# A change to a kernel

A Trainium2 kernel in raw Bass. Each change is traced through the code before it is run; then its result is given, and at the end why.

## The inputs

From the reference program:

~~~python
D_MODEL = 1024
BATCH = 1
SEQ = 256
DEPTH = 1
NORM_EPS = 1e-6
N_BRANCHES = 4
BRANCH_WIDTH = 512
D_FF = 4 * D_MODEL
Q_BLOCK = 128
DN_HEADS = 4
DN_HEAD_DIM = 128
DN_CONV = 4
DN_CHUNK = 64
MLA_HEADS = 4
MLA_Q_RANK = 256
MLA_KV_RANK = 128
MLA_NOPE = 128
MLA_ROPE = 64
MLA_V = 128
MLA_QK_DIM = MLA_NOPE + MLA_ROPE
ROPE_THETA = 10000.0
SG_GROUPS = 4
SG_GROUP_DIM = 128
SG_CHUNK = 128
FOX_HEADS = 4
FOX_HEAD_DIM = 128
IN_SPLITS = (
    3 * DN_HEADS * DN_HEAD_DIM,
    DN_HEADS * DN_HEAD_DIM,
    DN_HEADS,
    DN_HEADS,
    MLA_Q_RANK,
    MLA_KV_RANK,
    MLA_ROPE,
    SG_GROUPS * SG_GROUP_DIM,
    SG_GROUPS * SG_GROUP_DIM,
    3 * FOX_HEADS * FOX_HEAD_DIM,
    FOX_HEADS,
    N_BRANCHES * D_MODEL,
)
D_IN = sum(IN_SPLITS)
DEPTH_2 = 2
PLE_DIM = 256
N_EVEN = (DEPTH_2 + 1) // 2
N_ODD = DEPTH_2 // 2
SSD_HEADS = 16
SSD_HEAD_DIM = 64
SSD_INNER = SSD_HEADS * SSD_HEAD_DIM
SSD_GROUPS = 2
SSD_HPG = SSD_HEADS // SSD_GROUPS
SSD_STATE = 128
def setup_inputs(seed=0):
    out = dict(first_inputs(seed))
    for name, value in second_inputs(seed + 1).items():
        if name != "x":
            out[name + "_2"] = value
    return out
def setup_inputs(seed=0):
    import zlib
    import numpy as np
    out = dict(_drawn_inputs(seed))
    spreads = {}
    factors = {'mla_q_norm_g': 5.233,
     'mla_kv_norm_g': 3.37,
     'mla_qk_q_g': 5.053,
     'mla_qk_k_g': 5.242,
     'fox_q_norm_g': 4.035,
     'fox_k_norm_g': 4.323,
     'ssd_conv_b_2': 8.0,
     'ssd_d_2': 47.886,
     'ssd_norm_w_2': 200.0,
     'b_qkv_2': 8.0,
     'attn_sinks_2': 8.0,
     'b_o_2': 5.099,
     'b_ple_gate_2': 8.0,
     'dn_a_log': 32.6,
     'sg_v_norm_g': 3.476,
     'dn_dt_bias': 8.0,
     'dn_out_norm_g': 3.189}
    for name, (base, spread) in spreads.items():
        noise = np.random.default_rng([zlib.crc32(name.encode()), seed]).standard_normal(out[name].shape)
        drawn = base * np.exp(spread * noise) if base else spread * noise
        out[name] = jnp.asarray(drawn.astype(out[name].dtype))
    for name, factor in factors.items():
        out[name] = (out[name] * factor).astype(out[name].dtype)
    return out
~~~

## The kernel

This version passes the check below. Parts that the changes do not touch are left out, as marked.

~~~python
from contextlib import ExitStack
import numpy as np
import concourse.bass as bass
from concourse import mybir
F32 = mybir.dt.float32
F32R = mybir.dt.float32r
I32 = mybir.dt.int32
ACT = mybir.ActivationFunctionType
ALU = mybir.AluOpType
AX_X = mybir.AxisListType.X
P = 128
TOK = 256
NT = TOK // P
D = 1024
# ... lines 15 to 19 left out
W = 512
# ... lines 21 to 27 left out
SSD_H, SSD_D, SSD_N, SSD_G = 16, 64, 128, 2
# ... lines 29 to 41 left out
AHEAD = SPLIT - 1
# ... lines 43 to 90 left out
    for part, k0 in (("a", KD), ("b", 0)):
# ... lines 92 to 125 left out
    plan, at = {}, 0
# ... lines 127 to 156 left out
    at, cols = 0, []
# ... lines 158 to 170 left out
    out, at = {}, 0
# ... lines 172 to 175 left out
def build(nc, a, out):
# ... lines 177 to 183 left out
    with ctx:
# ... lines 185 to 192 left out
        XThi = sb("XThi", [P, KD, TOK], F32R)
        XTlo = sb("XTlo", [P, KD, TOK], F32R)
# ... lines 195 to 210 left out
        def con(name):
            at, n = C[name]
            return ct[:, at:at + n]
        ident = con("ident")
        ones = con("ones")
# ... lines 216 to 294 left out
        dtv = sb("dtv", [P, NT, SSD_H])
        da = sb("da", [P, NT, SSD_H])
        ea2 = sb("ea2", [P, SSD_H])
        acs = sb("acs", [P, 3, SSD_H])
        eac = sb("eac", [P, 2, SSD_H])
# ... lines 300 to 303 left out
        xdt = sb("xdt", [P, NT, D], where=m3a)
# ... lines 305 to 313 left out
        zz = sb("zz", [P, NT, D], where=m3)
        yd = sb("yd", [P, NT, D], where=m3)
        bmt = sb("bmt", [P, 2 * P], where=m3)
        cbm = sb("cbm", [P, 4, P], where=m3)
        em = sb("em", [P, 4, 4, P], where=m3)
        xe = sb("xe", [P, D], where=m3)
        hst = sb("hst", [P, D], where=m3)
        m3b = ExitStack()
        xbcT = sb("xbcT", [P, 12, TOK], where=m3b)
# ... lines 323 to 358 left out
        pm = ctx.enter_context(nc.psum_tensor("pm", [P, 4, BANK], F32))
# ... lines 360 to 367 left out
        S = {n: sem(n) for n in names}
# ... lines 369 to 378 left out
        def begun(name, n):
            return chunks[name][1] + n
# ... lines 381 to 440 left out
        def _(act):
            seq = [0]
            def link(ins):
                seq[0] += 1
                ins.then_inc(S["act_seq"], 1)
                act.wait_ge(S["act_seq"], seq[0])
            def fn(out_, in_, func, **k):
                return nc.scalar.activation(out_, in_, func, **k)
# ... lines 449 to 451 left out
            def high_halves(until):
                while split[0] < min(until, len(units)):
                    u = split[0]
                    w, k, nk, c0, width = units[u]
                    act.wait_ge(s_raw[u % RAW], 16 * arrived[u])
                    if u >= SPLIT:
                        act.wait_ge(S["w_used"], u - SPLIT + 1)
                    fn(whi[:, u % SPLIT, 0:nk, 0:width], raw[:, u % RAW, 0:nk, 0:width],
                       ACT.Copy).then_inc(S["w_hi"], 1)
                    split[0] += 1
# ... lines 462 to 468 left out
            def turn(name, hi, gain=None, first=0, stop=None):
                g0, n, nf = turns[name]
                for g in range(first, n if stop is None else stop):
# ... lines 472 to 474 left out
                    if gain is None:
                        fn(hi[:, 2 * g:2 * g + k, :], bank, ACT.Copy).then_inc(S["t_hi"], 1)
# ... lines 477 to 480 left out
            def turn_tile(name, hi, t):
                g0 = turns[name][0]
                for h in range(2):
# ... lines 484 to 486 left out
                    fn(hi[:, 4 * h:4 * h + 4, t * P:(t + 1) * P], bank, ACT.Copy).then_inc(S["t_hi"], 1)
# ... lines 488 to 504 left out
            fn(colA[:], pm[:, 0, 0:n_a], ACT.Copy)
            fn(colB[:], pm[:, 0, P:P + n_b], ACT.Copy).then_inc(S["cols"], 1)
# ... lines 507 to 527 left out
            fn(abc[:], accT("abc")[:, :, 0:ABC], ACT.Copy).then_inc(evac_at("abc")[0], 1)
# ... lines 529 to 536 left out
            sums = pm[:].rearrange("p a b -> p (a b)")
            link(fn(sums, sums, ACT.Ln, bias=eps6))
            logs()
            fn(sums, sums, ACT.Exp, scale=-0.5).then_inc(S["dn_rn"], 1)
            leave("z", zs[:], ACT.Silu)
            high_halves(begun("fq", 2) + AHEAD)
# ... lines 543 to 547 left out
            for j in range(2):
                fn(by_tile(d_br[diag(j)]), own(2, j), ACT.Copy)
# ... lines 550 to 553 left out
            high_halves(begun("fk", 3) + AHEAD)
            leave("fk", fx[:, :, W:2 * W])
            for s in range(6):
                for hf in range(2):
                    act.wait_ge(S["dn_t1"], 2 * s + hf + 1)
                    cols = slice(hf * TOK, (hf + 1) * TOK)
                    fn((d_t1 if s else d_x)[:, cols], pm[:, 2 * hf, 0:TOK], ACT.Copy).then_inc(S["dn_t1c"], 1)
# ... lines 561 to 565 left out
            fn(d_u, pm[:, 0:2, :].rearrange("p a b -> p (a b)"), ACT.Copy)
            fn(d_w.rearrange("p (k j s) -> p j k s", j=2, s=64), pm[:, 2:4, :].rearrange("p j (k s) -> p j k s", s=64), ACT.Copy).then_inc(S["dn_uws"], 1)
# ... lines 568 to 590 left out
            for t in range(NT):
                fn(abc[:, t, 8:8 + MLA_QR], abc[:, t, 8:8 + MLA_QR], ACT.Copy, scale=rs1[:, 24 + 2 * t:25 + 2 * t])
                last = fn(abc[:, t, 8 + MLA_QR:8 + 3 * P], abc[:, t, 8 + MLA_QR:8 + 3 * P], ACT.Copy,
                          scale=rs1[:, 25 + 2 * t:26 + 2 * t])
            last.then_inc(S["m_cn"], 1)
            high_halves(begun("gate0_0", 2) + AHEAD)
# ... lines 597 to 606 left out
            high_halves(begun("gate0_1", 3) + AHEAD)
# ... lines 608 to 615 left out
            fn(BRhi[:, branch_tiles(2), :].rearrange("p a b -> p (a b)"),
               pm[:, 0:2, :].rearrange("p a b -> p (a b)"), ACT.Copy).then_inc(S["s_hi"], 1)
# ... lines 618 to 624 left out
            for j in range(2):
                ready(f"ukv{j}")
                view = accT(f"ukv{j}").rearrange("p t (h d) -> p t h d", h=2)
                fn(mq[:, 1, :, 2 * j:2 * j + 2, 0:NOPE], view[:, :, :, 0:NOPE], ACT.Copy)
                fn(mv[:].rearrange("p t (h d) -> p t h d", h=4)[:, :, 2 * j:2 * j + 2, :],
                   view[:, :, :, NOPE:NOPE + P], ACT.Copy).then_inc(evac_at(f"ukv{j}")[0], 1)
# ... lines 631 to 633 left out
            for i in range(2):
                act.wait_ge(S["m_ss"], i + 1)
                rstd(rs[:, 8 * i:8 * i + 8], ss[:, 8 * i:8 * i + 8], QK, eps6).then_inc(S["m_rn"], 1)
                if i == 0:
                    squared(1)
                    high_halves(begun("gate2_0", 3) + AHEAD)
            gate(2, 0)
            high_halves(begun("br2_0", 0) + AHEAD)
            act.wait_ge(S["m_tn"], 1)
            fn(mT[:].rearrange("p a b -> p (a b)"), pm[:].rearrange("p a b -> p (a b)"), ACT.Copy)\
# ... lines 644 to 646 left out
            fn(mR[:].rearrange("p a b -> p (a b)"), pm[0:ROPE].rearrange("p a b -> p (a b)"), ACT.Copy)\
                .then_inc(S["m_trc"], 1)
            high_halves(begun("br2_0", 2) + AHEAD)
            act.wait_ge(S["f_t"], 1)
            for i in range(2):
                last = fn(fT[:, 4 * i:4 * i + 4, :].rearrange("p a b -> p (a b)"),
                          pm[:, 2 * i:2 * i + 2, :].rearrange("p a b -> p (a b)"), ACT.Copy,
                          scale=acol(("fox_q_norm_g", "fox_k_norm_g")[i]))
            last.then_inc(S["f_tc"], 1)
            high_halves(begun("br2_1", 1) + AHEAD)
# ... lines 657 to 666 left out
            def probabilities1(st):
                act.wait_ge(S["a_pt"], st + 1)
                fn(pT[:, st % 2], scores(st), ACT.Copy).then_inc(S["a_ptc"], 1)
            def outputs1(st):
                act.wait_ge(S["a_o"], st + 1)
                fn(heads_tiles(BRhi, st), pm[:, 2 * (st % 2), :], ACT.Copy).then_inc(S["a_hi"], 1)
            exponentials1(0)
            high_halves(begun("br2_1", 2) + AHEAD)
# ... lines 675 to 678 left out
            high_halves(begun("gate1_0", 1) + AHEAD)
            outputs1(1)
            high_halves(begun("gate1_0", 2) + AHEAD)
            exponentials1(2)
            high_halves(begun("gate1_0", 3) + AHEAD)
# ... lines 684 to 694 left out
            high_halves(begun("wo0", 1) + AHEAD)
# ... lines 696 to 709 left out
            fn(rb[:], pm[:, 0, 0:TOK], ACT.Copy).then_inc(S["r_rowc"], 1)
            for c in range(DFF // W):
# ... lines 712 to 716 left out
                fn(FFhi[:, 4 * c:4 * c + 4, :], f1s[:], ACT.Copy).then_inc(S["f1_hi"], 1)
# ... lines 718 to 725 left out
            def silu2(j):
                act.wait_ge(*evac_at(f"xbc{j}"))
                fn(xbcT[:, 4 * j:4 * j + 4, :], xbcT[:, 4 * j:4 * j + 4, :], ACT.Silu).then_inc(S["silu2"], 1)
# ... lines 729 to 731 left out
            silu2(1)
            high_halves(landed("dt") + AHEAD)
            logs()
            fn(ea2[:], headv("ssd_a_log"), ACT.Exp)
            act.wait_ge(S["dt_in"], 1)
            fn(sp_y[:], sp_y[:], ACT.Exp, scale=-1.0).then_inc(S["dt_e"], 1)
            high_halves(begun("xbc2", 2) + AHEAD)
            act.wait_ge(S["dt_done"], 1)
            fn(zz[:, :, 0:ZA], accT("dt")[:, :, SSD_H:], ACT.Silu).then_inc(evac_at("dt")[0], 1)
            high_halves(landed("xbc2") + AHEAD)
# ... lines 742 to 757 stand in the diff
                act.wait_ge(S["b_e0"], hb + 1)
                row = pm[:, row_bank(hb), :]
                fn(row, row, ACT.Exp).then_inc(S["b_e"], 1)
                if hb == 1:
                    leave("mz1", zz[:, :, ZA + ZB:D], ACT.Silu)
                    logs()
                if hb in (1, 4, 7):
                    high_halves(begun("sc0", (1, 4, 7).index(hb)) + AHEAD)
                if hb in (4, 6):
                    squares(hb // 2 - 2)
# ... lines 768 to 770 left out
            for c in range(2):
# ... lines 772 to 774 left out
                fn(BYhi[:, 8 + 4 * c:12 + 4 * c, :], accF(f"sb{c}"), ACT.Copy).then_inc(S["c_hi"], 1)
# ... lines 776 to 786 left out
            def feed_forward(i):
# ... lines 788 to 797 left out
                for c in range(-(-DFF2 // W)):
# ... lines 799 to 805 left out
                    fn(Hhi[:, 4 * c:4 * c + nf, :], fh[:, 0:nf, :], ACT.Copy).then_inc(S["h_hi"], 1)
# ... lines 807 to 815 left out
                def sigmoid(part, view):
                    act.wait_ge(S["g_x"], 2 * i + part + 1)
# ... lines 818 to 834 left out
            high_halves(begun("aq0", 2) + AHEAD)
# ... lines 836 to 848 left out
            for kv in range(AKV):
                here, there = 64 * (kv % 2), 64 * (1 - kv % 2)
                last = fn(akd[there:there + 64, kv, :], akr[here:here + 64, kv // 2, :], ACT.Copy)
# ... lines 852 to 862 left out
            def probabilities(st):
                act.wait_ge(S["a_pt"], st + 5)
                fn(wPT2[:, st % 2], scores(st), ACT.Copy).then_inc(S["a_ptc"], 1)
            def outputs(st):
                act.wait_ge(S["a_o"], st + 5)
                fn(AThi[:, st, :], pm[:, 2 * (st % 2), 0:TOK], ACT.Copy).then_inc(S["a_hi"], 1)
# ... lines 869 to 883 left out
        def _(v):
            seq = [0]
            V = nc.vector
            def link(ins):
                seq[0] += 1
                ins.then_inc(S["dve_seq"], 1)
                v.wait_ge(S["dve_seq"], seq[0])
# ... lines 891 to 905 left out
            def turn_tile(name, hi, lo, t):
                g0 = turns[name][0]
                for h in range(2):
# ... lines 909 to 911 left out
                    part = slice(4 * h, 4 * h + 4), slice(t * P, (t + 1) * P)
                    V.tensor_tensor(lo[:, part[0], part[1]], bank, hi[:, part[0], part[1]].bitcast(F32),
# ... lines 914 to 916 left out
            def variance(out_, sums, n, eps):
                return V.tensor_scalar(out_, sums, 1.0 / n, eps, ALU.mult, ALU.add)
# ... lines 919 to 922 left out
            def refine_columns(first, n):
                cols = [slice(c, c + 1) for c in range(first, first + n)]
# ... lines 925 to 966 left out
            for t in range(NT):
                last = V.tensor_scalar(ang_0[:, t], con("freq"), posf[:, t:t + 1], None, ALU.mult)
# ... lines 969 to 986 left out
            for j, name in enumerate(("dq", "dk", "dv")):
# ... lines 988 to 999 left out
                if j == 0:
                    v.wait_ge(S["s_wt"], 1)
                    V.tensor_tensor(swT[:], pm[:, 3, :].rearrange("p (g t) -> p g t", g=4),
                                    con("tri").unsqueeze(1).to_broadcast([P, 4, P]), ALU.mult)
# ... lines 1004 to 1032 left out
            sums = pm[:, 0, 0:16].rearrange("p (k h) -> p k h", h=4)
            V.tensor_copy(ncs[:], pm[:, 0, 16:24].rearrange("p (t h) -> p t h", t=NT))
            link(V.tensor_copy(gcs[:, 0:2, :], sums[:, 0:2, :]))
            V.tensor_tensor(gcs[:, 2:4, :], sums[:, 2:4, :], gcs[:, 0:2, :], ALU.subtract).then_inc(S["dn_gcs"], 1)
# ... lines 1037 to 1063 left out
            def level_mask(s):
                V.tensor_tensor(by_tile(d_mls[s % 2]), by_tile(d_lt),
                                con(f"lvl{s}").unsqueeze(1).to_broadcast([P, 8, 64]), ALU.mult).then_inc(S["dn_ml"], 1)
            level_mask(0)
            v.wait_ge(S["dn_ml"], 1)
            V.tensor_tensor(by_tile(d_y), con("identc").unsqueeze(1).to_broadcast([P, 8, 64]), by_tile(d_mls[0]),
# ... lines 1070 to 1074 left out
            for s in range(2, 6):
                for hf in range(2):
                    half = slice(hf * TOK, (hf + 1) * TOK)
                    v.wait_ge(S["dn_pq"], 2 * (s - 2) + hf + 1)
                    V.tensor_tensor(d_x[:, half], d_x[:, half], pm[:, 2 * hf + 1, 0:TOK], ALU.subtract)\
                        .then_inc(S["dn_xn"], 1)
                    V.tensor_tensor(d_y[:, half], d_y[:, half], pm[:, 2 * hf, 0:TOK], ALU.subtract)\
# ... lines 1082 to 1089 left out
            for hf in range(2):
                half = slice(hf * TOK, (hf + 1) * TOK)
                v.wait_ge(S["dn_pq"], 8 + hf + 1)
                V.tensor_tensor(d_y[:, half], d_y[:, half], pm[:, 2 * hf, 0:TOK], ALU.subtract).then_inc(S["dn_y"], 1)
# ... lines 1094 to 1159 left out
            for g in range(4):
                half = pm[:, g // 2, (g % 2) * TOK:(g % 2 + 1) * TOK].rearrange("p (n t) -> p n t", n=NT)
                last = V.scalar_tensor_tensor(out=half, in0=half, scalar=acol("sg_v_norm_g", g),
# ... lines 1163 to 1168 left out
            for h in range(4):
                row = pm[:, 2 + h // 2, (h % 2) * TOK:(h % 2) * TOK + TOK]
                V.scalar_tensor_tensor(out=fD[:, h, 0:P], in0=row[:, 0:P], scalar=ncs[:, 0, h:h + 1],
                                       in1=con("causal0"), op0=ALU.subtract, op1=ALU.add)
# ... lines 1173 to 1284 left out
            def per_head(col):
                return col.unsqueeze(col.ndim).to_broadcast(list(col.shape) + [SSD_D])
            def by_head(ap):
                return ap.rearrange("p (h d) -> p h d", d=SSD_D)
            for j in range(3):
                v.wait_ge(S["w_used"], landed(f"xbc{j}"))
                for back in range(4):
                    for f in range(4 * j, 4 * j + 4):
                        w, x = bcol("ssd_conv_w", 12 * (3 - back) + f), accF(f"xbc{j}")[:, f % 4, 0:TOK - back]
                        if back == 0:
                            last = V.tensor_scalar(xbcT[:, f, :], x, w, bcol("ssd_conv_b", f), ALU.mult, ALU.add)
                        else:
                            last = V.scalar_tensor_tensor(out=xbcT[:, f, back:], in0=x, scalar=w,
                                                          in1=xbcT[:, f, back:], op0=ALU.mult, op1=ALU.add)
# ... lines 1299 to 1301 left out
                if j == 1:
                    turn("p0", PThi, PTlo)
                    v.wait_ge(S["w_used"], landed("dt"))
                    gd = accT("dt")[:, :, 0:SSD_H]
                    link(V.tensor_tensor(gd, gd, headv("ssd_dt_bias").unsqueeze(1).to_broadcast([P, NT, SSD_H]),
# ... lines 1307 to 1311 left out
                    for t in range(NT):
                        V.tensor_tensor(by_head(yd[:, t, :]),
                                        by_head(pm[:, 2 * t:2 * t + 2, :].rearrange("p a b -> p (a b)")),
                                        per_head(headv("ssd_d")), ALU.mult)
                    v.wait_ge(S["dt_e"], 1)
                    softplus = softplus_tail(logit[:], sp_y[:], SSD_H,
                                             acc[:, chunks["dt"][0] % 2, 0, SSD_H + ZA:BANK], 0, 32)
                    V.tensor_copy(dtv[:], softplus)
                    V.scalar_tensor_tensor(out=da[:], in0=softplus, scalar=-1.0,
                                           in1=ea2[:].unsqueeze(1).to_broadcast([P, NT, SSD_H]),
                                           op0=ALU.mult, op1=ALU.mult).then_inc(S["dt_done"], 1)
            v.wait_ge(S["dt_done"], 1)
            for t in range(NT):
# ... lines 1325 to 1338 stand in the diff
            link(V.tensor_tensor(by_head(off), by_head(off), per_head(eac[:, 0, :]), ALU.mult))
            V.tensor_tensor(yd[:, 1, :], off, yd[:, 1, :], ALU.add).then_inc(S["s_yod"], 1)
            def short_input(c):
                v.wait_ge(S["w_used"], landed(f"sh{c}"))
                v.wait_ge(*evac_at(f"sc{c}"))
                gated = accF(f"sh{c}")
                link(V.tensor_tensor(gated, gated, scc[:], ALU.mult))
                for back in range(3):
                    for f in range(4):
                        w = bcol("sc_conv_w", 8 * (2 - back) + 4 * c + f)
                        x = gated[:, f, 0:TOK - back]
# ... lines 1350 to 1367 left out
            def decays(hb):
                c, first = hb // 4, 8 * (hb // 2 % 2) + 4 * (hb % 2)
                v.wait_ge(S["b_row"], hb + 1)
                for r in range(4):
                    row = pm[:, row_bank(hb), r * P:(r + 1) * P]
                    last = V.scalar_tensor_tensor(out=row, in0=row, scalar=acs[:, c, first + r:first + r + 1],
                                                  in1=con("strict"), op0=ALU.subtract, op1=ALU.mult)
                last.then_inc(S["b_e0"], 1)
            def products(hb):
                v.wait_ge(S["b_e"], hb + 1)
                if hb >= 4:
                    v.wait_ge(S["b_y"], hb - 3)
# ... lines 1380 to 1393 stand in the diff
            for hb in range(8):
# ... lines 1395 to 1402 stand in the diff
            refine_columns(0, 4)
            y4 = yd[:].rearrange("p t (g d) -> p (t g) d", g=2)
            for k in range(4):
                last = V.tensor_scalar(y4[:, k, :], y4[:, k, :], rs[:, k:k + 1], None, ALU.mult)
            last.then_inc(S["y_n"], 1)
            short_output(0)
            short_input(1)
            short_output(1)
            turn("y", BYhi[:, 0:8, :], BYlo[:, 0:8, :], lambda f: bcol("ssd_norm_w", f))
            def staged(turned, t, c):
# ... lines 1413 to 1424 left out
            def normed(n, at, turned, t):
# ... lines 1426 to 1435 left out
                for c in range(2):
                    cols = slice(c * W, (c + 1) * W)
# ... lines 1438 to 1461 left out
            def feed_forward(i):
# ... lines 1463 to 1477 left out
                def gate(part, c, t, whole=True):
                    cols = slice(c * W, (c + 1) * W)
# ... lines 1480 to 1484 left out
                    v.wait_ge(S["g_s"], 2 * i + part + 1)
# ... lines 1486 to 1489 left out
                    v.wait_ge(S["x_end"], 2 * i + part + 1)
                    if whole:
                        V.engine_nop().then_inc(evac_at(name)[0], 1)
                both = slice(0, NT)
# ... lines 1494 to 1499 left out
                else:
                    v.wait_ge(S["t_half"], 5)
                    gate(1, 1, slice(0, 1), False)
                    v.wait_ge(S["w_used"], landed("pg1_1"))
                    gate(2, 1, slice(1, 2))
# ... lines 1505 to 1548 left out
        def _(pe):
            T = nc.tensor
            def turn(name, src, first=0, stop=None):
                g0, n, nf = turns[name]
                for g in range(first, n if stop is None else stop):
                    if g0 + g >= 4:
                        pe.wait_ge(S["t_lo"], g0 + g - 3)
                    for f in range(min(2, nf - 2 * g)):
                        for t in range(NT):
                            k = 2 * g + f
                            last = T.transpose(pm[:, (g0 + g) % 4, f * TOK + t * P:f * TOK + (t + 1) * P],
                                               src[:, t, k * P:(k + 1) * P], ident)
                    last.then_inc(S["t_pe"], 1)
            def turn_tile(name, n, t):
                for h in range(2):
                    g = turns[name][0] + 2 * t + h
                    pe.wait_ge(S["xh"], 4 * n + 2 * t + h + 1)
                    for f in range(4):
                        k = 4 * h + f
                        last = T.transpose(pm[:, g % 4, f * P:(f + 1) * P], X[:, t, k * P:(k + 1) * P], ident)
# ... lines 1569 to 1576 left out
            def unit_T(name, u, hi, lo, t):
                n, first, _, kt, width, _, _ = chunks[name]
                s, tok = u % SPLIT, slice(t * P, (t + 1) * P)
# ... lines 1580 to 1587 left out
            def tiles_apart(name, hi, lo, half, between=None, apart=APART):
# ... lines 1589 to 1591 left out
                for t in range(NT):
# ... lines 1593 to 1598 left out
                    if t == 0 and half:
# ... lines 1600 to 1602 left out
            def product(name, hi, lo, start=0, stop=None, ready=None):
# ... lines 1604 to 1607 left out
                for u in range(first + start, end if stop is None else first + stop):
# ... lines 1609 to 1612 left out
                    for i in range(units[u][2]):
# ... lines 1614 to 1616 left out
                        if mode == "T":
                            for t in range(NT):
                                tok = slice(t * P, (t + 1) * P)
# ... lines 1620 to 1623 left out
                        else:
                            for f in range(width // P):
                                o = acc[:, n % 2, f // 2, (f % 2) * TOK:(f % 2 + 1) * TOK]
                                fs = slice(f * P, (f + 1) * P)
# ... lines 1628 to 1633 left out
            def mm(o, lhs, rhs, start=True, stop=True, **k):
                return T.matmul(o, lhs, rhs, start=start, stop=stop, **k)
# ... lines 1636 to 1638 left out
            T.transpose(pm[:, 3, 0:P], ident, ident).then_inc(S["eye"], 1)
            pe.wait_ge(S["r_in"], 32)
            T.transpose(pm[:, 0, 0:n_a], rowsA[0:n_a, :], ident[0:n_a, 0:n_a])
            T.transpose(pm[:, 0, P:P + n_b], rowsB[0:n_b, :], ident[0:n_b, 0:n_b]).then_inc(S["cols"], 1)
# ... lines 1643 to 1654 left out
            for g in range(4):
                last = T.transpose(pm[:, 3, g * P:(g + 1) * P], sw[:, g, :], ident)
# ... lines 1657 to 1659 left out
            def from_x(name, start=0, stop=None):
                product(name, XThi, XTlo, start, stop)
# ... lines 1662 to 1673 left out
            mm(pm[:, 0, 20:24], con("tri"), nlf[:, 1, :], start=False).then_inc(S["dn_gc"], 1)
# ... lines 1675 to 1697 left out
            for i in range(0, 1024, P):
                T.transpose(flat(i), kT[:, i:i + P], ident)
                last = T.transpose(flat(2 * BANK + i), d_v[:, i:i + P], ident)
            last.then_inc(S["dn_kv"], 1)
            from_x("fk", 3, 4)
            from_x("fv", 0, 1)
            pe.wait_ge(S["dn_vb"], 1)
            pe.wait_ge(S["dn_y1"], 1)
            def blocks(hf, bank, lhs, rhs):
                for k in range(4):
                    for j in range(2):
                        at = slice(hf * TOK + 64 * k, hf * TOK + 64 * k + 64)
                        moving = ident[diag(j), diag(j)] if rhs is None else rhs[diag(j), at]
                        last = mm(pm[diag(j), 2 * hf + bank, 64 * k:64 * k + 64], lhs[diag(j), at], moving)
# ... lines 1712 to 1714 left out
            from_x("fv", 1, 2)
            for s in range(1, 6):
# ... lines 1717 to 1728 left out
                from_x(*(("fv", s + 1, s + 2) if s < 3 else ("sv", s - 3, s - 2)))
            pe.wait_ge(S["dn_y"], 3)
            for i in range(8):
                at, cols = slice(64 * i, 64 * i + 64), slice(P * i, P * i + P)
                for j in range(2):
                    mm(flat(P * i)[diag(j)], d_y[diag(j), at], d_vb[diag(j), cols])
            for i in range(8):
                for j in range(2):
                    last = mm(pm[:, 2 + j, 64 * i:64 * i + 64], d_kbe[diag(j), P * i:P * i + P],
                              d_y[diag(j), 64 * i:64 * i + 64])
            last.then_inc(S["dn_uw"], 1)
            from_x("sv", 3, 4)
            from_x("su", 0, 1)
            for n in range(4):
                t, r = n // 2, 64 * (n % 2)
                rows = slice(r, r + 64)
# ... lines 1745 to 1747 left out
                if n:
                    pe.wait_ge(S["sc_s"], n)
                    for h in range(4):
                        last = mm(pm[rows, 0, h * P:(h + 1) * P], d_w[:, tile(h) + r:tile(h) + r + 64],
                                  d_s[:, h * P:(h + 1) * P])
                    last.then_inc(S["sc_ws"], 1)
                    from_x(*(("su", 2, 3), ("gate0_0", 0, 1), ("gate0_0", 2, 3))[n - 1])
                    for h in range(4):
                        mm(o_bank[:, h * P:(h + 1) * P], qT[:, tile(h) + r:tile(h) + r + 64],
                           d_s[:, h * P:(h + 1) * P], start=h == 0, stop=False, skip_group_check=True)
                pe.wait_ge(S["sc_vn"], n + 1)
                for h in range(4):
                    i = tile(h)
                    last = mm(o_bank[:, h * P:(h + 1) * P], d_at[rows, i // 2:i // 2 + 64], d_vn[rows, i:i + P],
                              start=n == 0 and h == 0, stop=True, skip_group_check=True)
                    if n < 3:
                        last = mm(pm[:, 3, h * P:(h + 1) * P], d_kdec[rows, i:i + P], d_vn[rows, i:i + P])
                last.then_inc(S["sc_su"], 1)
                from_x(*(("su", 1, 2), ("su", 3, 4), ("gate0_0", 1, 2), ("gate0_0", 3, 4))[n])
            from_x("gate0_1", 0, 3)
# ... lines 1768 to 1771 left out
            from_x("gate0_1", 3, 4)
            def half(name, hi, lo, u, i):
                n, first, _, kt, width, mode, _ = chunks[name]
                if u == 0 and i == 0:
                    enter(name)
                if i == 0:
                    pe.wait_ge(S["w_lo"], first + u + 1)
                at, k = (first + u) % SPLIT, UK * u + i
                wh, wl = whi[:, at, i, 0:width], wlo[:, at, i, 0:width]
                if mode == "F":
                    for f in range(width // P):
                        o = acc[:, n % 2, f // 2, (f % 2) * TOK:(f % 2 + 1) * TOK]
                        fs = slice(f * P, (f + 1) * P)
                        T.matmul(o, wh[:, fs], hi[:, k, :], start=k == 0 and f % 2 == 0, stop=False,
                                 skip_group_check=True)
                        T.matmul(o, wh[:, fs], lo[:, k, :], start=False, stop=False, skip_group_check=True)
                        last = T.matmul(o, wl[:, fs], hi[:, k, :], start=False, stop=k == kt - 1,
                                        skip_group_check=True)
                else:
                    for t in range(NT):
                        tok = slice(t * P, (t + 1) * P)
                        o = acc[:, n % 2, t, 0:width]
                        T.matmul(o, hi[:, k, tok], wh, start=k == 0 and name not in CONTINUED, stop=False)
                        T.matmul(o, hi[:, k, tok], wl, start=False, stop=False)
                        last = T.matmul(o, lo[:, k, tok], wh, start=False, stop=k == kt - 1 and name not in PARTIAL)
                if i == 1:
                    last.then_inc(S["w_used"], 1)
# ... lines 1799 to 1801 left out
            def score1(st):
# ... lines 1803 to 1806 left out
                for j in range(2):
                    h = 2 * (st % 2) + j
                    for t in range(NT):
                        o = scores(st)[:, j, P * t:P * t + P * (t + 1)]
                        n = P * (t + 1)
                        if st < 2:
                            mm(o, mT[:, h, t * P:(t + 1) * P], mT[:, 4 + h, 0:n], stop=False)
                            last = mm(o, mR[:, h, t * P:(t + 1) * P], mR[:, 4 + h, 0:n], start=False)
                        else:
                            last = mm(o, fT[:, h, t * P:(t + 1) * P], fT[:, 4 + h, 0:n])
                last.then_inc(S["a_sc"], 1)
            def transposed1(st):
                pe.wait_ge(S["a_p"], st + 1)
                for j in range(2):
                    for k in range(3):
                        last = T.transpose(scores(st)[:, j, k * P:(k + 1) * P],
                                           pS[:, st % 2, j, k * P:(k + 1) * P], ident)
                last.then_inc(S["a_pt"], 1)
            def mixed1(st):
                pe.wait_ge(S["a_ptc"], st + 1)
                for j in range(2):
# ... lines 1828 to 1831 left out
                    mm(o, values[0], pt[:, 0:2 * P], stop=False)
                    last = mm(o[:, P:TOK], values[1], pt[:, 2 * P:3 * P], start=False)
# ... lines 1834 to 1836 left out
            for g in range(4):
                for n in range(NT):
                    last = mm(pm[:, g // 2, (g % 2) * TOK + n * P:(g % 2) * TOK + (n + 1) * P],
# ... lines 1840 to 1842 left out
            for h in range(4):
                row = pm[:, 2 + h // 2, (h % 2) * TOK:(h % 2 + 1) * TOK]
                mm(row, nlf[:, 0, h:h + 1].to_broadcast([P, P]), span("tri", "ones"), stop=False)
                last = mm(row[:, P:TOK], nlf[:, 1, h:h + 1].to_broadcast([P, P]), con("tri"), start=False)
# ... lines 1847 to 1852 left out
            from_x("gate2_0")
            from_x("gate2_1")
            pe.wait_ge(S["m_rope"], 2)
            for i in range(2):
                for h in range(4):
                    for t in range(NT):
                        last = T.transpose(flat((i * 4 + h) * TOK + t * P), mq[:, i, t, h, 0:NOPE], ident)
# ... lines 1860 to 1863 left out
            for i in range(2):
                for h in range(4):
                    for t in range(NT):
                        last = T.transpose(flat((i * 4 + h) * TOK + t * P)[0:ROPE], mq[:, i, t, h, NOPE:QK], ident)
# ... lines 1868 to 1871 left out
            for k in range(8):
                for t in range(NT):
                    last = T.transpose(flat(k * TOK + t * P), fx[:, t, k * P:(k + 1) * P], ident)
# ... lines 1875 to 1880 left out
            half("gate1_0", XThi, XTlo, 0, 0)
            transposed1(0)
            half("gate1_0", XThi, XTlo, 0, 1)
            mixed1(0)
            transposed1(1)
            half("gate1_0", XThi, XTlo, 1, 0)
            mixed1(1)
            half("gate1_0", XThi, XTlo, 1, 1)
            score1(2)
            from_x("gate1_0", 2, 3)
            score1(3)
            from_x("gate1_0", 3, 4)
            half("gate1_1", XThi, XTlo, 0, 0)
            transposed1(2)
            half("gate1_1", XThi, XTlo, 0, 1)
            mixed1(2)
            transposed1(3)
            half("gate1_1", XThi, XTlo, 1, 0)
            half("gate1_1", XThi, XTlo, 1, 1)
            mixed1(3)
            from_x("gate1_1", 2, 4)
            from_branch("br1_0")
            from_branch("br1_1")
            from_x("gate3_0")
            from_x("gate3_1")
# ... lines 1906 to 1924 left out
            for t in range(NT):
                last = mm(pm[:, 0, t * P:(t + 1) * P], rs[:, t:t + 1].to_broadcast([P, P]), ident)
# ... lines 1927 to 1945 left out
            pe.wait_ge(*turned("p0")(0))
            for t in range(NT):
                for f in range(8):
                    last = T.transpose(flat(t * D + f * P), xbcT[:, f, t * P:(t + 1) * P], ident)
            last.then_inc(S["s_xs"], 1)
            product("xbc2", XThi, XTlo, 1, 4)
            from_x("mz0")
            from_x("mz1", 0, 1)
            pe.wait_ge(S["s_xd"], 2)
            pe.wait_ge(S["silu2"], 3)
# ... lines 1956 to 1970 stand in the diff
            for g in range(2):
                last = mm(pm[:, 2 + g, :], bmt[:, g * P:(g + 1) * P], xe[:, g * W:(g + 1) * W])
            last.then_inc(S["s_st"], 1)
            from_x("mz1", 3, 4)
            pe.wait_ge(S["s_stc"], 1)
            for g in range(2):
                last = mm(pm[:, 2 + g, :], xbcT[:, 10 + g, P:2 * P], hst[:, g * W:(g + 1) * W])
            last.then_inc(S["s_yo"], 1)
            def rows(hb):
                c, first = hb // 4, 8 * (hb // 2 % 2) + 4 * (hb % 2)
                if hb >= 3:
                    pe.wait_ge(S["b_m"], hb - 2)
                elif hb == 2:
                    pe.wait_ge(S["s_yod"], 1)
                for r in range(4):
                    last = mm(pm[:, row_bank(hb), r * P:(r + 1) * P],
                              da[:, c, first + r:first + r + 1].to_broadcast([P, P]), con("tri"))
                last.then_inc(S["b_row"], 1)
# ... lines 1989 to 1996 stand in the diff
                    last = mm(pm[:, 2, at:at + SSD_D], em[:, hb % 4, r, :], xdt[:, b // 2, x:x + SSD_D])
                last.then_inc(S["b_y"], 1)
            rows(0)
            rows(1)
# ... lines 2001 to 2008 stand in the diff
            from_x("sh0")
            from_x("sb0")
            from_x("sc1")
            from_x("sh1")
            from_x("sb1")
            for c in range(2):
                product(f"mo{c}a", BYhi[:, KD:], BYlo[:, KD:], ready=lambda j: (S["c_lo"], j // 2 + 1))
            pe.wait_ge(S["y_n"], 1)
            turn("y", yd)
            product("mo0b", BYhi[:, 0:KD], BYlo[:, 0:KD], ready=turned("y"))
# ... lines 2019 to 2049 left out
            def score(st):
# ... lines 2051 to 2055 left out
                for j in range(2):
                    r = slice(64 * j, 64 * j + 64)
                    keys = akr[r, kv // 2, :] if kv % 2 == j else akd[r, kv, :]
                    mm(scores(st)[:, j, 0:P], aqT[r, st, 0:P], keys[:, 0:P])
                    last = mm(scores(st)[:, j, P:3 * P], aqT[r, st, P:TOK], keys)
                last.then_inc(S["a_sc"], 1)
            def transposed(st):
                pe.wait_ge(S["a_p"], st + 5)
                for h in range(2):
                    for j in range(3):
                        last = T.transpose(scores(st)[:, h, j * P:(j + 1) * P],
                                           wS2[:, st % 2, h, j * P:(j + 1) * P], ident)
                last.then_inc(S["a_pt"], 1)
            def mixed(st):
                kv = st // 2
                pe.wait_ge(S["a_ptc"], st + 5)
                for j in range(2):
                    o = pm[64 * j:64 * j + 64, 2 * (st % 2), 0:TOK]
                    pt = wPT2[:, st % 2, j]
                    mm(o, av[:, 0, kv * AD:(kv + 1) * AD], pt[:, 0:2 * P], stop=False)
                    last = mm(o[:, P:TOK], av[:, 1, kv * AD:(kv + 1) * AD], pt[:, 2 * P:3 * P], start=False)
                last.then_inc(S["a_o"], 1)
            def query(k):
                half("aq1", XThi, XTlo, k // 2, k % 2)
            def out_tile(name, at, i):
                half(name, AThi[:, at:at + 2], ATlo[:, at:at + 2], 0, i)
            def between(st):
# ... lines 2083 to 2095 left out
                else:
                    half("ao0c", AThi[:, 4:8], ATlo[:, 4:8], 0, st - 6)
# ... lines 2098 to 2173 left out
~~~

## The check

Each version is built for the chip and then run in the instruction-level simulator with its race detector on. The run must end, and the outputs must be finite and agree with the reference within bounds. A version can fail by a data race, a semaphore race, a deadlock, NaN or inf, wrong values, a read of memory that it has not written, or a refusal by the build. The simulator fills memory that was never written with NaN and refuses most reads of bytes that still belong to an earlier tile. The race detector takes semaphore waits and drains, with what follows from them, as order. Queue order serves between TensorE's matmuls and transposes, except in the row-tile case below; on another engine it does not order a compute instruction's write after an earlier compute instruction's read, whatever the distance. It also counts as data races, when nothing orders them, two engines on one PSUM bank and 32-partition quadrant, reads included; two matmuls from different row tiles of one tiling mode into one bank and quadrant; and two Pool instructions in which different Q7 cores both read or both write the same 16 partitions, the cores being counted from each operand's start partition. A wait on an engine's compute instruction covers its earlier compute instructions. Most reads of SBUF or PSUM bytes last written under another tensor's name are refused, padding included.

## Change 1, to the kernel above

~~~diff
--- before.py
+++ after.py
@@ -742,16 +742,15 @@
             silu2(2)
             leave("mz0", zz[:, :, ZA:ZA + ZB], ACT.Silu)
             logs()
-            high_halves(begun("mz1", 1) + AHEAD)
             act.wait_ge(S["s_bt"], 1)
-            fn(bmt[:], pm[:, 1, 0:2 * P], ACT.Copy).then_inc(S["s_btc"], 1)
             act.wait_ge(S["s_acc"], 1)
             fn(eac[:], acs[:, 1:3, :], ACT.Exp).then_inc(S["s_eac"], 1)
+            fn(bmt[:], pm[:, 3, 0:2 * P], ACT.Copy).then_inc(S["s_btc"], 1)
             high_halves(begun("mz1", 3) + AHEAD)
             act.wait_ge(S["s_st"], 1)
             fn(hst[:], pm[:, 2:4, :].rearrange("p a b -> p (a b)"), ACT.Copy).then_inc(S["s_stc"], 1)
             def squares(b):
-                act.wait_ge(S["b_yd"], b + 1)
+                act.wait_ge(S["b_yd"], 2 * b + 2)
                 t, cols = b // 2, slice((b % 2) * W, (b % 2 + 1) * W)
                 return fn((xe, hst)[t][:, cols], yd[:, t, cols], ACT.Square, accum_out=ss[:, b:b + 1])
             for hb in range(8):
@@ -1325,14 +1324,16 @@
                 x = by_head(pm[:, 2 * t:2 * t + 2, :].rearrange("p a b -> p (a b)"))
                 V.tensor_tensor(by_head(xdt[:, t, :]), x, per_head(dtv[:, t, :]), ALU.mult).then_inc(S["s_xd"], 1)
             v.wait_ge(S["s_cb"], 1)
-            V.tensor_tensor(cbm[:], pm[:, 0, :].rearrange("p (k s) -> p k s", s=P),
+            V.tensor_tensor(cbm[:], pm[:, 2, :].rearrange("p (k s) -> p k s", s=P),
                             con("tri").unsqueeze(1).to_broadcast([P, 4, P]), ALU.mult)
             v.wait_ge(S["s_ac"], 1)
-            sums = pm[:, 2, 0:3 * SSD_H].rearrange("p (k h) -> p k h", k=3)
+            sums = pm[:, 3, 2 * P:2 * P + 3 * SSD_H].rearrange("p (k h) -> p k h", k=3)
             link(V.tensor_copy(acs[:, 0:2, :], sums[:, 0:2, :]))
             V.tensor_tensor(acs[:, 2, :], sums[:, 2, :], acs[:, 0, :], ALU.subtract).then_inc(S["s_acc"], 1)
             v.wait_ge(S["s_eac"], 1)
-            V.tensor_tensor(by_head(xe[:]), by_head(xdt[:, 0, :]), per_head(eac[:, 1, :]), ALU.mult)\
+            link(V.tensor_tensor(acs[:, 2, :], eac[:, 1, :], dtv[:, 0, :], ALU.mult))
+            V.tensor_tensor(by_head(xe[:]), by_head(pm[:, 0:2, :].rearrange("p a b -> p (a b)")),
+                            per_head(acs[:, 2, :]), ALU.mult)\
                 .then_inc(S["s_xe"], 1)
             v.wait_ge(S["s_yo"], 1)
             off = pm[:, 2:4, :].rearrange("p a b -> p (a b)")
@@ -1380,14 +1381,15 @@
                 V.scalar_tensor_tensor(out=em[:, hb % 4], in0=pm[:, row_bank(hb), :].rearrange("p (r s) -> p r s", s=P),
                                        scalar=1.0, in1=cbm[:, hb // 2, :].unsqueeze(1).to_broadcast([P, 4, P]),
                                        op0=ALU.min, op1=ALU.mult).then_inc(S["b_m"], 1)
-            def finished(b):
-                y = yd[:, b // 2, (b % 2) * W:(b % 2 + 1) * W]
-                v.wait_ge(S["b_y"], 2 * b + 2)
-                link(V.tensor_tensor(pm[:, 2, :], pm[:, 2, :], y, ALU.add))
+            def finished(hb):
+                at = slice((hb % 4) * TOK, (hb % 4 + 1) * TOK)
+                y, o = yd[:, hb // 4, at], pm[:, 2, (hb % 2) * TOK:(hb % 2 + 1) * TOK]
+                v.wait_ge(S["b_y"], hb + 1)
+                link(V.tensor_tensor(o, o, y, ALU.add))
                 v.wait_ge(*evac_at("dt"))
                 for c in range(2):
                     v.wait_ge(*evac_at(f"mz{c}"))
-                V.tensor_tensor(y, pm[:, 2, :], zz[:, b // 2, (b % 2) * W:(b % 2 + 1) * W], ALU.mult)\
+                V.tensor_tensor(y, o, zz[:, hb // 4, at], ALU.mult)\
                     .then_inc(S["b_yd"], 1)
             decays(0)
             decays(1)
@@ -1395,8 +1397,9 @@
                 products(hb)
                 if hb < 6:
                     decays(hb + 2)
-                if hb % 2:
-                    finished(hb // 2)
+                if hb:
+                    finished(hb - 1)
+            finished(7)
             short_input(0)
             v.wait_ge(S["y_ss"], 1)
             link(variance(rv[:, 0:4], ss[:, 0:4], W, 1e-5))
@@ -1956,15 +1959,15 @@
             for c in range(2):
                 for g in range(2):
                     k = 2 * c + g
-                    last = mm(pm[:, 0, k * P:(k + 1) * P], xbcT[:, 8 + g, c * P:(c + 1) * P],
+                    last = mm(pm[:, 2, k * P:(k + 1) * P], xbcT[:, 8 + g, c * P:(c + 1) * P],
                               xbcT[:, 10 + g, c * P:(c + 1) * P])
             last.then_inc(S["s_cb"], 1)
             for g in range(2):
-                last = T.transpose(pm[:, 1, g * P:(g + 1) * P], xbcT[:, 8 + g, 0:P], ident)
+                last = T.transpose(pm[:, 3, g * P:(g + 1) * P], xbcT[:, 8 + g, 0:P], ident)
             last.then_inc(S["s_bt"], 1)
             for c in range(2):
-                mm(pm[:, 2, c * SSD_H:(c + 1) * SSD_H], con("tri"), da[:, c, :])
-            mm(pm[:, 2, 2 * SSD_H:3 * SSD_H], ones, da[:, 0, :]).then_inc(S["s_ac"], 1)
+                mm(pm[:, 3, 2 * P + c * SSD_H:2 * P + (c + 1) * SSD_H], con("tri"), da[:, c, :])
+            mm(pm[:, 3, 2 * P + 2 * SSD_H:2 * P + 3 * SSD_H], ones, da[:, 0, :]).then_inc(S["s_ac"], 1)
             from_x("mz1", 1, 3)
             pe.wait_ge(S["s_btc"], 1)
             pe.wait_ge(S["s_xe"], 1)
@@ -1989,8 +1992,8 @@
             def heads_out(hb):
                 b, half = hb // 2, hb % 2
                 pe.wait_ge(S["b_m"], hb + 1)
-                if b and not half:
-                    pe.wait_ge(S["b_yd"], b)
+                if b:
+                    pe.wait_ge(S["b_yd"], hb - 1)
                 for r in range(4):
                     at = (4 * half + r) * SSD_D
                     x = (b % 2) * W + at
@@ -2001,8 +2004,9 @@
             from_x("sc0", 0, 1)
             rows(2)
             for hb in range(8):
-                if hb in (0, 3, 6):
-                    from_x("sc0", hb // 3 + 1, hb // 3 + 2)
+                if hb % 4:
+                    part = 2 + hb - 1 - hb // 4
+                    half("sc0", XThi, XTlo, part // 2, part % 2)
                 heads_out(hb)
                 if hb < 5:
                     rows(hb + 3)
~~~

### Trace

1. The diff, in order.
 - ACT: `high_halves(begun("mz1", 1) + AHEAD)` goes. The `bmt` copy moves after the `eac` exponential and reads bank 3 instead of bank 1. `squares(b)` waits for `b_yd >= 2 * b + 2`.
 - DVE set-up: `cbm` reads bank 2 (was 0). `sums` reads bank 3 columns 256..303 (was bank 2). A new linked product overwrites `acs[:, 2, :]`, and `xe` is formed from PSUM banks 0-1.
 - DVE `finished` works per `hb` on 256 columns of bank 2 and increments `b_yd` 8 times instead of 4. The loop calls `finished(hb - 1)`, then `finished(7)`.
 - PE set-up: the `s_cb` products go to bank 2, the B transposes and the `s_ac` sums to bank 3.
 - PE `heads_out`: from hb = 2 it waits for `b_yd >= hb - 1`. The `sc0` fillers become `half` calls.

2. Are banks 2 and 3 free when `s_cb` writes them? They held x for tile 1 (`flat(t * D + f * P)`, t = 1). PE first passes `pe.wait_ge(S["s_xd"], 2)`, so both `xdt` reads are complete. The earlier `yd` reads are earlier DVE instructions, which that wait also covers.

3. Bank 3 has three users. PE writes columns 0..255 (`s_bt`), then 256..303 (`s_ac`). DVE reads after `v.wait_ge(S["s_ac"], 1)` and increments `s_acc`. ACT reads columns 0..255 only after `act.wait_ge(S["s_acc"], 1)`, so PE's sums and DVE's reads are both done. The `start` flags clear bits and not data, and no group stays open there. The `bmt` move is what keeps ACT off the bank while the others use it.

4. Bank 2: DVE reads `cbm` after `s_cb`. PE next writes bank 2 in the `s_st` products, behind `pe.wait_ge(S["s_xe"], 1)`. The increment of `s_xe` is on a later DVE instruction than the `cbm` read. PE also waits for `s_btc` before reusing bank 3. Both banks are ordered here.

5. Does `xe` still find x in banks 0-1? The t = 0 transposes filled them. The old `s_cb` and `s_bt` targets 0 and 1 are gone, and no printed instruction between writes either one; `from_x` writes `acc`. `rows(0)` comes after `s_st`, which waited for `s_xe`. The instruction has one PSUM tensor input and one SBUF input, which is legal for VectorE.

6. The new write to `acs[:, 2, :]`: ACT reads `acs[:, 1:3, :]` for `eac`, and DVE waits for `s_eac` first, so the overwrite is ordered. The `link` orders it before `xe` reads it. Later readers take `acs[:, c, ...]` with c = 0 or 1. The value is x · (exp · dt), the old product regrouped. `dtv` is covered by `v.wait_ge(S["dt_done"], 1)`.

7. Does the removed `high_halves` starve PE? `from_x("mz1", 1, 3)` needs units 1 and 2. ACT's next call, `begun("mz1", 3) + AHEAD`, is reached after `s_bt`, `s_acc` and `s_eac`. PE issues `s_bt` and `s_ac` before that `from_x`. The last unit of the call waits for `w_used` of first + 3 + AHEAD - SPLIT = first + 2, that is mz1 units 0 and 1. Unit 1's high half is made before that call, at `leave("mz0", ...)`, so no cycle appears. The producer of `w_lo` is left out.

8. The `sc0` parts: hb = 1, 2, 3 give 2, 3, 4; hb = 4 gives none; hb = 5, 6, 7 give 5, 6, 7. With unit 0 from `from_x("sc0", 0, 1)`, all eight k are made once and in order. `w_used` rises at parts 3, 5, 7. The name `half` bound inside `heads_out` is local to it, so the outer function survives. ACT's call at hb = 7 needs `w_used` of first + 1, which unit 0 gives.

9. Counts of `b_yd`: `squares(0)` at ACT hb = 4 needs 2, from `finished(1)` at DVE trip 2. `squares(1)` at hb = 6 needs 4, from `finished(3)` at trip 4, after `products(4)`, which needs `b_e >= 5`, already given by ACT hb = 4. On PE, `heads_out(2)` needs 1, from trip 1; `heads_out(7)` needs 6, from `finished(5)` in trip 6. The total is 8. No cycle is found.

10. Bank 2 in the loop: does anything separate `heads_out(1)` from `finished(0)`? DVE trip 1 issues `products(1)`, `decays(3)`, `finished(0)`. `finished(0)` waits for `b_y >= 1`, which `heads_out(0)` gives, then runs `link(V.tensor_tensor(o, o, y, ALU.add))` on bank 2 columns 0..255 over all 128 partitions. On PE, `heads_out(1)` waits only for `b_m >= 2`; with b = 0, `if b:` skips the `b_yd` wait. It writes bank 2 columns 256..511. The increment making `b_m` 2 sits on `products(1)`, ahead of `finished(0)`. PE's other work before it, `rows(3)` and a `half` of `sc0`, waits for `b_m >= 1` and weight semaphores, none printed as following `finished(0)`.

11. Do disjoint columns help? The Trainium skill's PSUM page says a different address in the same bank and quadrant still collides, and asks for guarding by bank × quadrant. Both accesses cover four quadrants of bank 2.

12. Middle trip: `heads_out(4)` waits for `b_yd >= 3`, which is `finished(2)`, and `b_m >= 5`. `finished(3)` follows `products(4)` and waits for `b_y >= 4`. Again nothing orders the pair. Last: `heads_out(7)` waits for `b_yd >= 6` and `b_m >= 8`; `finished(6)` needs `b_y >= 7` and follows `products(7)`. The pattern holds for every neighbouring pair. The old code waited for both heads_out of a block before `finished`, and for `b_yd >= b` before the next block.

13. Weighing: the set-up moves in steps 2 to 6 are ordered, and counts and fillers close. The half-bank pipelining leaves PE writes and DVE reads and writes on bank 2 unordered from hb = 1 on. The detector works from order, so the report should not depend on timing. The forecast is a data race, first between `heads_out(1)` and `finished(0)`.

Verdict before the run: it fails with a data race (chance of passing: 4 in 100).

### Result

The version failed with a data race.

~~~text
PsumBankConflict: PSUM bank conflict (core 0): DVE READ(pm) and the earlier PE WRITE(pm) both use PSUM bank 6, partitions 0-31, and nothing orders them: the earlier instruction is PE instruction #3671 and engine DVE is only synchronized with PE instructions through #3655.
Prior Instruction I-9101 :  PE Matmult out=[dt.float32@pm_set+1472:[[2048, 128], [1, 64]]] in=[dt.float32@xdt_set+448:[[2048, 128], [1, 64]], dt.float32@em_set+896:[[2048, 128], [1, 128]]] start_tensor_calc=True stop_tensor_calc=True tile_size=(128, 128) tile_position=(0, 0)  update:S[b_y]++1
Current Instruction I-4329 : DVE TensorTensor wait:S[b_y]>=1 out=[dt.float32@pm_set+1024:[[2048, 128], [1, 256]]] in=[dt.float32@pm_set+1024:[[2048, 128], [1, 256]], dt.float32@yd_set:[[2048, 128], [1, 256]]] op=AluOpType.add  update:S[dve_seq]++1
~~~

## Trying a fix

Step 10 found it: the prior Matmult (I-9101, PE #3671) is a `heads_out(1)` write from column 256, and I-4329 is the first add of `finished(0)`. Bank 6 is `pm` bank 2. DVE, synchronized through #3655, and PE must alternate there; step 12's pairs included.

~~~diff
--- before.py
+++ after.py
@@ -1993,6 +1993,6 @@
                 b, half = hb // 2, hb % 2
                 pe.wait_ge(S["b_m"], hb + 1)
-                if b:
-                    pe.wait_ge(S["b_yd"], hb - 1)
+                if hb:
+                    pe.wait_ge(S["b_yd"], hb)
                 for r in range(4):
                     at = (4 * half + r) * SSD_D
~~~

Each `heads_out(hb)` now follows `finished(hb - 1)`, which already waits for `heads_out(hb - 1)`, so every pair on bank 2 is ordered. The risk is a cycle: `finished(hb - 1)` needs `products(hb)` and, through `decays(hb + 2)`, `rows(hb + 2)`. PE issues those rows after `heads_out(hb - 1)`, ahead of the new wait, so none appears. Left-out readers of `b_yd` remain a small risk. Chance of passing: 90 in 100.

The patched version passed the check.

The pass bears out that the added order suffices: with `pe.wait_ge(S["b_yd"], hb)` no access pair on bank 2 in the loop is open. That cures the fault and keeps half-block finishing, giving up the overlap of `heads_out(hb)`, and of the TensorE work queued behind it, with `finished(hb - 1)`. "a `heads_out(1)` write from column 256" is false of I-9101, which is the last matmul of `heads_out(1)` and starts at column 448. The patched version was not run on a chip.

## Why change 1 failed

Two engines on one PSUM bank and 32-partition quadrant need an order, whatever the columns; the check's text and the Trainium skill's PSUM page give the rule. Before the change, `finished` waited for both halves of a block and the next block for `finished`. A chip would be harmed when the accesses overlap in time: the PSUM page gives `PSUM_COLLISION`, wrong reads and mostly dropped writes.

The trace in hindsight. Steps 10 and 11 decided it, and they hold. A recount gives the trace's numbers: `sc0` parts 2 to 7, the `w_used` thresholds first + 2 and first + 1, the `squares` needs 2 and 4 of `b_yd`, and 8 increments. The later pairs of step 12 are unordered too by the code; the run showed only the first. The patched version keeps the set-up moves of steps 2 to 6, the dropped `high_halves` call of step 7, the `sc0` halves of step 8 and the count of 8 of step 9, so the check accepts those. The PE waits of step 9 became 2 for `heads_out(2)` and 7 for `heads_out(7)`. Step 7 left the producer of `w_lo` open because its lines are left out.

To carry over. When a change lets two engines work on different columns of one PSUM bank, check that semaphore waits or drains order every pair of accesses by different engines to one bank and 32-partition quadrant, reads included; disjoint columns do not separate the engines.
